# A change to a kernel

A Trainium2 kernel in Tile. Each change is traced through the code before it is run; then its result is given, and at the end why.

## The inputs

From the reference program:

~~~python
D_MODEL = 1024
BATCH = 1
SEQ = 512
DEPTH = 2
HEAD_DIM = 64
SWA_Q_HEADS = 8
SWA_KV_HEADS = 2
SWA_G = SWA_Q_HEADS // SWA_KV_HEADS
DSA_Q_HEADS = 8
DSA_KV_HEADS = 1
DSA_G = DSA_Q_HEADS // DSA_KV_HEADS
IDX_HEADS = 8
IDX_DIM = 32
TOPK_MAX = 256
WINDOW = 128
BLOCK = 128
ROPE_THETA = 10000.0
PLE_DIM = 256
MIX_WIDTH = (SWA_Q_HEADS + DSA_Q_HEADS) * HEAD_DIM
D_FF = -(-(8 * D_MODEL) // (3 * 256)) * 256
DN_ALPHA = (2 * DEPTH) ** 0.25
DN_BETA = (8 * DEPTH) ** -0.25
LN_EPS = 1e-5
NEG = -1e30
IN_SIZES = (SWA_Q_HEADS * HEAD_DIM, SWA_KV_HEADS * HEAD_DIM, SWA_KV_HEADS * HEAD_DIM,
            DSA_Q_HEADS * HEAD_DIM, DSA_KV_HEADS * HEAD_DIM, DSA_KV_HEADS * HEAD_DIM,
            IDX_HEADS * IDX_DIM, IDX_DIM, IDX_HEADS)
IN_COLS = sum(IN_SIZES)
kernel_name = "hymba_swa_sink_dsa_deepnorm_ple"
_drawn_inputs = setup_inputs
def setup_inputs(seed: int = 0) -> dict:
    key = jax.random.key(seed)
    ks = jax.random.split(key, 20)
    nrm = lambda k, shape, scale: jax.random.normal(k, shape, jnp.float32) * scale
    L = DEPTH
    offs = jax.random.randint(ks[2], (BATCH, 1), 0, 1024)
    positions = (offs + jnp.arange(SEQ)[None, :]).astype(jnp.int32)
    return {
        "x": nrm(ks[0], (BATCH, SEQ, D_MODEL), 1.0),
        "p": nrm(ks[1], (DEPTH, BATCH, SEQ, PLE_DIM), 1.0),
        "positions": positions,
        "ln_in_g": 1.0 + nrm(ks[3], (D_MODEL,), 0.02),
        "ln_in_b": nrm(ks[4], (D_MODEL,), 0.02),
        "w_in": nrm(ks[5], (L, D_MODEL, IN_COLS), D_MODEL ** -0.5),
        "attn_sinks": nrm(ks[6], (L, SWA_Q_HEADS), 0.5),
        "idx_k_g": 1.0 + nrm(ks[7], (L, IDX_DIM), 0.02),
        "idx_k_b": nrm(ks[8], (L, IDX_DIM), 0.02),
        "w_o": nrm(ks[9], (L, MIX_WIDTH, D_MODEL), DN_BETA * MIX_WIDTH ** -0.5),
        "ln1_g": 1.0 + nrm(ks[10], (L, D_MODEL), 0.02),
        "ln1_b": nrm(ks[11], (L, D_MODEL), 0.02),
        "w_gu": nrm(ks[12], (L, D_MODEL, 2 * D_FF), D_MODEL ** -0.5),
        "w_down": nrm(ks[13], (L, D_FF, D_MODEL), DN_BETA * D_FF ** -0.5),
        "w_pg": nrm(ks[14], (L, D_MODEL, D_MODEL), D_MODEL ** -0.5),
        "w_pp": nrm(ks[15], (L, PLE_DIM, D_MODEL), DN_BETA * PLE_DIM ** -0.5),
        "ln2_g": 1.0 + nrm(ks[16], (L, D_MODEL), 0.02),
        "ln2_b": nrm(ks[17], (L, D_MODEL), 0.02),
    }
def setup_inputs(seed=0):
    import zlib
    import numpy as np
    out = dict(_drawn_inputs(seed))
    spreads = {}
    factors = {'ln_in_g': 2.79, 'attn_sinks': 22.689, 'idx_k_g': 8.0, 'idx_k_b': 8.0, 'ln_in_b': 2.898}
    for name, (base, spread) in spreads.items():
        noise = np.random.default_rng([zlib.crc32(name.encode()), seed]).standard_normal(out[name].shape)
        drawn = base * np.exp(spread * noise) if base else spread * noise
        out[name] = __import__('jax').numpy.asarray(drawn.astype(out[name].dtype))
    for name, factor in factors.items():
        out[name] = (out[name] * factor).astype(out[name].dtype)
    return out
~~~

## The kernel

This version passes the check below. Parts that the changes do not touch are left out, as marked.

~~~python
import math
from contextlib import ExitStack, nullcontext
import numpy as np
import concourse.bass as bass
import concourse.tile as tile
from concourse import mybir
from concourse._compat import with_exitstack
F32 = mybir.dt.float32
F32R = mybir.dt.float32r
BF16 = mybir.dt.bfloat16
I32 = mybir.dt.int32
AF = mybir.ActivationFunctionType
OP = mybir.AluOpType
L = 2
S = 512
D = 1024
NT = S // 128
KT = D // 128
HD = 64
NH = 8
IH = 8
ID = 32
TOPK = 128
FF = 2816
PD = 256
EPS = 1e-5
ALPHA = (2 * L) ** 0.25
NEG = -1e30
TAKEN = -3e38
THETA = 10000.0
QA, KA, QB, KB, QI, NIN = 0, 512, 768, 1280, 1408, 1704
NSLOT, NTMP = 28, 12
D_GI, D_KI, D_K, D_Q, AHEAD = 9.0, 13.0, 8.0, 18.0, 2
IDX_PACE, NSTART, R_MAIN, R_TOP = 1.5, 2, 0.75, 0.001
LAG = dict(a=1, b=2)
QS = [("a", 0), ("a", 1), ("b", 0), ("b", 1)]
class Order:
    def __init__(self):
        self.now = 0.0
        self.held = []
    def later(self, delay, fn):
        self.held.append((self.now + delay, fn))
    def tick(self, cost):
        self.now += cost
        while self.held and self.held[0][0] <= self.now:
            self.held.pop(0)[1]()
    def flush(self):
        while self.held:
            self.held.pop(0)[1]()
    def run(self, *streams, credit=True):
        live = [[0.0, n, g, r] for n, (g, r) in enumerate(streams)]
        waited = set()
        while live:
            live.sort(key=lambda e: e[:2])
            for e in live:
                try:
                    c = next(e[2])
                except StopIteration:
                    live.remove(e)
                    break
                if c is None:
                    waited.add(e[1])
                else:
                    c, pace = c if isinstance(c, tuple) else (c, c)
                    if e[1] in waited and not credit:
                        e[0] = max([e[0]] + [o[0] for o in live if o[1] not in waited])
                    waited.discard(e[1])
                    e[0] += pace / e[3]
                    self.tick(c)
                    break
            else:
                assert self.held, "every stream waits"
                self.held.pop(0)[1]()
@with_exitstack
def hybrid_kernel(ctx: ExitStack, tc: tile.TileContext, x, p, positions, ln_in_g, ln_in_b, w_in,
                  attn_sinks, idx_k_g, idx_k_b, w_o, ln1_g, ln1_b, w_gu, w_down, w_pg, w_pp,
                  ln2_g, ln2_b, inv_freq, out):
    nc = tc.nc
    PE, V, A, G, SP = nc.tensor, nc.vector, nc.scalar, nc.gpsimd, nc.sync
    const = ctx.enter_context(tc.tile_pool(name="const", bufs=1))
    wst = ctx.enter_context(tc.tile_pool(name="wst", bufs=3))
    wsp = ctx.enter_context(tc.tile_pool(name="wsp", bufs=5))
    slots = ctx.enter_context(tc.tile_pool(name="slots", bufs=NSLOT))
    tmp = ctx.enter_context(tc.tile_pool(name="tmp", bufs=NTMP))
    small = ctx.enter_context(tc.tile_pool(name="small", bufs=4))
    psum = ctx.enter_context(tc.tile_pool(name="psum", bufs=1, space=bass.MemoryType.PSUM))
    order = Order()
    def bank(tag, bufs, dt=F32):
        return psum.tile([128, 512], dt, name="bank", tag="bank", bufs=8)
    def acc():
        return bank("acc", 4)
    def slot(dt=F32R):
        return slots.tile([128, 512], dt, name="slot", tag="slot")
    def t2k(dt=F32):
        return tmp.tile([128, 512], dt, name="t2k", tag="t2k")
    def sm(n, name):
        return small.tile([128, n], F32, name=name, tag=name)
    def bcast_row(dst, src_ap, off, n):
        return SP.dma_start(dst, bass.AP(tensor=src_ap.tensor, offset=src_ap.offset + off, ap=[[0, 128], [1, n]]))
    posi = const.tile([128, NT], I32, name="posi")
    invf = const.tile([128, 48], F32, name="invf")
    posf = const.tile([128, NT], F32, name="posf")
    sink = const.tile([128, L, NH], F32, name="sink")
    nsink = const.tile([128, L, NH], F32, name="nsink")
    ikg = const.tile([128, L, ID], F32, name="ikg")
    ikb = const.tile([128, L, ID], F32, name="ikb")
    fh = const.tile([128, KT, S], F32R, name="fh")
    fl = const.tile([128, KT, S], F32R, name="fl")
    xt = []
    for t in range(NT):
        xt.append(const.tile([128, D], F32, name=f"x{t}"))
    idf = const.tile([128, 128], F32, name="idf")
    idr = const.tile([128, 128], F32R, name="idr")
    def load_x(t):
        for c in (slice(0, 512), slice(512, D)) if t == 0 else (slice(0, D),):
            SP.dma_start(xt[t][:, c], x[0, t * 128:(t + 1) * 128, c])
    gb4 = t2k()
    for i, row in enumerate((ln_in_g, ln_in_b)):
        SP.dma_start(gb4[2 * i:2 * i + 2], bass.AP(tensor=row.tensor, offset=row.offset, ap=[[512, 2], [1, 512]]))
    load_x(0)
    A.dma_start(posi, bass.AP(tensor=positions.tensor, offset=positions.offset, ap=[[1, 128], [128, NT]]))
    A.dma_start(invf, bass.AP(tensor=inv_freq.tensor, offset=inv_freq.offset, ap=[[0, 128], [1, 48]]))
    gb = {}
    def load_gb(key, g_ap, b_ap, off):
        g_t = const.tile([128, D], F32, name="lng", tag="lng")
        b_t = const.tile([128, D], F32, name="lnb", tag="lnb")
        for dst, src in ((g_t, g_ap), (b_t, b_ap)):
            tc.keep_in_program_order(bcast_row(dst, src, off, D))
        gb[key] = (g_t, b_t)
    wq = []
    def plan(a, *cols, extra=False):
        wq.append((a, cols, extra))
    def rows(w, k, a, c0, c1):
        return w[k * 128:(k + a) * 128, c0:c1]
    def plan_down(w, f):
        wq.append(("raw", w, f))
        for name in ("11", "t1", "21", "t2", "22", "t3", "t4"):
            wq.append(("op", name, name == "t4"))
    GROUPS = ((0, 1), (2, 3), (4, 5), (6, 7), (8, 9), (10,))
    for l in range(L):
        for k, a in ((0, 3), (3, 3), (6, 2)):
            plan(a, rows(w_in[l], k, a, QI, NIN))
        for c in (QA, QA + 256, KA, QB, QB + 256):
            if c == KA:
                for k in range(0, KT, 2):
                    plan(2, rows(w_in[l], k, 2, KA, KA + 256), rows(w_in[l], k, 2, KB, KB + 128))
                continue
            for k in range(0, KT, 4):
                plan(4, rows(w_in[l], k, 4, c, c + 256), extra="halves")
        for k0 in (0, 4):
            for h in range(2):
                for k in range(k0, k0 + 4, 2):
                    plan(2, rows(w_o[l], k, 2, h * 512, (h + 1) * 512))
        for fs in GROUPS:
            for f in fs:
                for c in (f * 256, FF + f * 256):
                    for k in range(0, KT, 4):
                        plan(4, rows(w_gu[l], k, 4, c, c + 256))
            if len(fs) == 2:
                plan_down(w_down[l], fs[0])
            else:
                for h in range(2):
                    plan(2, rows(w_down[l], 2 * fs[0], 2, h * 512, (h + 1) * 512))
        for h in range(2):
            for k in range(0, KT, 2):
                plan(2, rows(w_pg[l], k, 2, h * 512, (h + 1) * 512), extra=h == 1)
            plan(2, rows(w_pp[l], 0, 2, h * 512, (h + 1) * 512), extra=h == 1)
    wst_live, w_live = {}, {}
    W_AHEAD, ST_AHEAD = 5, 3
    X_AT = {1: 1, 3: 2, 4: 3}
    wpos = dict(dma=0, split=0, use=0, room=W_AHEAD)
    quarter = {}
    def w_dma(i):
        if wq[i][0] == "op":
            return
        if wq[i][0] == "raw":
            _, w, f = wq[i]
            for q in ("11", "12", "21", "22"):
                h = int(q[1]) - 1
                quarter[q] = [slot(F32) for _ in range(2)]
                for j in range(2):
                    r = (2 * (f + j) + int(q[0]) - 1) * 128
                    SP.dma_start(quarter[q][j], w[r:r + 128, h * 512:(h + 1) * 512])
            return
        a, cols, _ = wq[i]
        n = sum(ap.shape[1] for ap in cols)
        st = wst.tile([128, 1024], F32, name="wst", tag="wst")
        sv = st[:, :a * n].rearrange("p (a n) -> p a n", a=a)
        o = 0
        for ap in cols:
            SP.dma_start(sv[:, :, o:o + ap.shape[1]], ap.rearrange("(a p) n -> p a n", p=128))
            o += ap.shape[1]
        wst_live[i] = st
        if i in X_AT:
            load_x(X_AT[i])
    def w_split(i):
        if wq[i][0] == "raw":
            return
        if wq[i][0] == "op":
            src = quarter[wq[i][1]]
            wpos["room"] -= 1
            w = wsp.tile([128, 2, 1024], F32R, name="wsp", tag="wsp")
            w = w.rearrange("p s (a n) -> p s a n", a=2)
            for j in range(2):
                A.copy(w[:, 0, j], src[j])
                G.tensor_tensor(w[:, 1, j], src[j], w[:, 0, j], OP.subtract)
            if wq[i][1] == "11":
                quarter["t4"] = src
            if wq[i][1] == "t1":
                with tc.issue_after(quarter["after"]):
# ... lines 211 to 216 left out
        st = wst_live.pop(i)
        if extra is True:
            w = [[slot()[:, :n] for _ in range(a)] for _ in range(2)]
            for k in range(a):
                A.copy(w[0][k], st[:, k * n:(k + 1) * n])
                V.tensor_tensor(w[1][k], st[:, k * n:(k + 1) * n], w[0][k], OP.subtract)
            w_live[i] = w
        elif extra == "halves":
            wpos["room"] -= 1
            w = wsp.tile([128, 2, 1024], F32R, name="wsp", tag="wsp")
            src = st.rearrange("p (m h i) -> p m h i", m=16, h=2)
            dst = [w[:, r].rearrange("p (h m i) -> p m h i", h=2, m=16) for r in range(2)]
            A.copy(dst[0], src)
            G.tensor_tensor(dst[1], src, dst[0], OP.subtract)
            w_live[i] = [[[w[:, r, h * 512 + k * 128:h * 512 + (k + 1) * 128] for h in range(2)]
                          for k in range(a)] for r in range(2)]
        else:
            wpos["room"] -= 1
            w = wsp.tile([128, 2, 1024], F32R, name="wsp", tag="wsp")
            A.copy(w[:, 0, :a * n], st[:, :a * n])
            G.tensor_tensor(w[:, 1, :a * n], st[:, :a * n], w[:, 0, :a * n], OP.subtract)
            w = w[:, :, :a * n].rearrange("p s (a n) -> p s a n", a=a)
            w_live[i] = [[w[:, r, k] for k in range(a)] for r in range(2)]
    def w_sums(after):
        q = quarter
        q["after"] = after
        q["t1"], q["t2"] = ([t2k() for _ in range(2)] for _ in range(2))
        with tc.issue_after(after):
            for j in range(2):
                V.tensor_tensor(q["t1"][j], q["12"][j], q["11"][j], OP.subtract)
                V.tensor_tensor(q["t2"][j], q["22"][j], q["t1"][j], OP.subtract)
                V.tensor_tensor(q["12"][j], q["22"][j], q["12"][j], OP.subtract)
        q["t3"] = q["12"]
    def w_pump():
        while True:
            go = False
            staged = sum(e[0] != "op" for e in wq[wpos["split"]:wpos["dma"]])
            if wpos["dma"] < len(wq) and staged < ST_AHEAD:
                w_dma(wpos["dma"])
                wpos["dma"] += 1
                go = True
            i = wpos["split"]
            if i < wpos["dma"] and (wpos["room"] or wq[i][0] == "raw" or wq[i][2] is True and wq[i][0] != "op"):
                w_split(i)
                wpos["split"] += 1
                go = True
            if not go:
                return
    def w_take():
        i = wpos["use"]
        if wq[i][0] == "raw":
            i += 1
        wpos["use"] = i + 1
        assert i in w_live, (i, wpos)
        return w_live.pop(i)
    def w_rel():
        wpos["room"] += 1
        w_pump()
    def mm3(o, sh, sl, mh, ml, start, stop, again=False):
        PE.matmul(o, sh, mh, start=start, stop=False, skip_group_check=again)
        PE.matmul(o, sh, ml, start=False, stop=False, skip_group_check=again)
        PE.matmul(o, sl, mh, start=False, stop=stop, skip_group_check=again)
    jp = const.tile([128, 128], I32, name="jp")
    G.iota(jp, pattern=[[1, 128]], base=0, channel_multiplier=-1)
    V.tensor_scalar(idf, jp, 0.0, None, op0=OP.is_equal)
    V.tensor_copy(idr, idf)
    causal = const.tile([128, S], F32, name="causal")
    G.memset(causal[:, :S - 128], 0.0)
    V.tensor_scalar(causal[:, S - 128:], jp, 0.0, NEG, op0=OP.is_gt, op1=OP.mult)
    win = const.tile([128, 256], F32, name="win")
# ... lines 287 to 289 left out
    for i in range(4):
        ps = bank("gb", 4)
        PE.matmul(ps, idf[:4, i, None].to_broadcast([4, 128]), gb4[:4], start=True, stop=True)
        gb_in.append(ps)
    def tok(t):
        return slice(t * 128, (t + 1) * 128)
    def rstd_of(var, n=1, of=1):
# ... lines 297 to 302 left out
        for _ in range(3):
# ... lines 304 to 309 left out
    def ln_stats(t, h):
        if h == 0:
            stats[t] = small.tile([128, 2, 6], F32, name="bst", tag="bst")
        V.bn_stats(stats[t][:, h, :], xt[t][:, h * 512:(h + 1) * 512])
    def squares(t, nm):
        var = sm(1, "lnvar")
        last["squares"] = A.activation(t2k().bitcast(BF16), xt[t], AF.Square, bias=nm, accum_out=var).ins
        return var
    def ln_in_sums(t):
        total, mean = sm(1, "lnsum1"), sm(1, "lnm")
        A.activation(t2k().bitcast(BF16), xt[t], AF.Copy, accum_out=total)
        A.mul(mean, total, -1.0 / D)
        stats[t] = mean, squares(t, mean)
# ... lines 323 to 358 left out
    def behind(ins, fn):
        def f(*args):
            with tc.issue_after(ins):
                fn(*args)
        return f
    def to_features(t):
        ts = slice(t * 128, (t + 1) * 128)
        for j in range(KT // 4):
            ps = bank("tp", 2)
            for i in range(4):
                k = 4 * j + i
                PE.transpose(ps[:, i * 128:(i + 1) * 128], xt[t][:, k * 128:(k + 1) * 128], idf)
            pv = ps.rearrange("p (a n) -> p a n", a=4)
            last["copy"] = A.copy(fh[:, 4 * j:4 * j + 4, ts], pv).ins
            V.tensor_tensor(fl[:, 4 * j:4 * j + 4, ts], pv, fh[:, 4 * j:4 * j + 4, ts], OP.subtract)
    G.tensor_copy(posf, posi)
    tab64 = const.tile([128, NT, 2, 64], F32, name="tab64")
    tab32 = const.tile([128, NT, 2, 32], F32, name="tab32")
    def split_bits(v, bits):
        e = math.floor(math.log2(abs(v)))
        q = 2.0 ** (e - bits + 1)
        return math.floor(v / q) * q
    def rotary():
# ... lines 382 to 387 left out
        for period, bits, terms in ((2 * math.pi * 4096, 7, 6), (2 * math.pi, 11, 4)):
# ... lines 389 to 400 left out
            if bits == 7:
                yield
            for pr in products:
                G.tensor_tensor(ang[:, :n], pr, ang[:, :n], OP.add)
# ... lines 405 to 410 left out
        G.tensor_scalar(kk[:, :n], kk[:, :n], -2.0, 1.0, op0=OP.mult, op1=OP.add)
        s3 = aa[:, :n].rearrange("p (t f) -> p t f", t=NT)
        c3 = kk[:, :n].rearrange("p (t f) -> p t f", t=NT)
        for tab, f0, h in ((tab64, 0, 32), (tab32, 32, 16)):
            A.copy(tab[:, :, 0, :h], c3[:, :, f0:f0 + h])
            A.copy(tab[:, :, 0, h:], c3[:, :, f0:f0 + h])
            A.copy(tab[:, :, 1, :h], s3[:, :, f0:f0 + h])
            G.tensor_scalar(tab[:, :, 1, h:], s3[:, :, f0:f0 + h], -1.0, 1.0, op0=OP.mult, op1=OP.mult)
    w_pump()
# ... lines 420 to 425 left out
    bcast_row(sink.rearrange("p a b -> p (a b)"), attn_sinks, 0, L * NH)
    def rope(src, t, n, d, hi, lo, dup, each=False, top=None):
        h = d // 2
        tab = tab64 if d == 64 else tab32
        tab = tab[:, t:t + n] if each else tab[:, t, None].to_broadcast([128, n, 2, d])
        t12 = t2k()[:, :2 * n * d].rearrange("p (n c d) -> p n c d", n=n, c=2)
        V.tensor_tensor(t12, src[:, :, None].to_broadcast([128, n, 2, d]), tab, OP.mult)
        t1, t2 = t12[:, :, 0], t12[:, :, 1]
        G.tensor_tensor(t1.rearrange("p n (u i) -> p n u i", u=2), t1.rearrange("p n (u i) -> p n u i", u=2),
                        t2.rearrange("p n (u i) -> p n u i", u=2)[:, :, ::-1], OP.add)
        s = t1 if dup == 1 else t1[:, :, None, :].to_broadcast([128, n, dup, d])
        (top or A.copy)(hi, s)
        G.tensor_tensor(lo, s, hi, OP.subtract)
    def turn(dst, src, n):
        ps = bank("tp", 2, F32R)
        for i in range(n):
            PE.transpose(ps[:, i * 128:(i + 1) * 128], src[:, i * 128:(i + 1) * 128], idr)
        A.copy(dst, ps[:, :n * 128])
    ALL = ((0, 1), (2, 3))
    TAIL = ((0,), (1,), (2,), (3,))
    def from_f(t, k):
        return fh[:, k, tok(t)], fl[:, k, tok(t)]
    def take(n):
        return [w_take() for _ in range(n)]
    def project(ws, n, blocks, lhs, done, rel=0):
        ks = [(i, r, len(w[0])) for i, w in enumerate(ws) for r in range(len(w[0]))]
        ps = [acc() for _ in blocks]
        for k, (i, r, a) in enumerate(ks):
            for o, t in zip(ps, blocks):
                mm3(o[:, :n], *lhs(t, k), ws[i][0][r], ws[i][1][r], k == 0, k == len(ks) - 1)
            if i < rel and r == a - 1:
                w_rel()
            yield 3 * len(blocks) * 0.218 * n / 512
        for o, t in zip(ps, blocks):
            done(t, o)
    for l in range(L):
        kT = {(c, s): slot() for c in range(3) for s in range(2)}
        kiT = slot()
        qiT, qT, work, wi, vt, ma = {}, {}, {}, {}, {}, {}
        ready = set()
        kin, kmv, turned, wide = {}, {}, [], []
        def gi_out(t, ps):
# ... lines 468 to 477 left out
            if t > 0:
                wi[t] = small.tile([128, IH], F32, name="wi", tag="wi", bufs=4)
                V.tensor_scalar(wi[t], ps[:, 288:296], IH ** -0.5 * ID ** -0.5, None, op0=OP.mult)
                qs = [slot(), slot()]
                r1 = ps[:, :256].rearrange("p (n d) -> p n d", n=IH)
                for j in range(2):
                    qv = qs[j].rearrange("p (n u s d) -> p n u s d", n=4, u=2, s=2)
                    rope(r1[:, 4 * j:4 * j + 4], t, 4, ID, qv[:, :, :, 0], qv[:, :, :, 1], 2, top=G.tensor_copy)
            if u == 1:
# ... lines 487 to 489 left out
                for i in range(2):
                    V.scalar_tensor_tensor(kn[:, i], kn[:, i], rs[:, i:i + 1], ikb[:, l], op0=OP.mult, op1=OP.add)
                ks = slot()
                iv = ks[:, :256].rearrange("p (t s u d) -> p t s u d", t=2, s=2, u=2)
                rope(kn, t0, 2, ID, iv[:, :, 0], iv[:, :, 1], 2, each=True, top=G.tensor_copy)
            def turns():
                if u == 1:
                    turn(kiT[:, t0 * 128:(t + 1) * 128], ks, 2)
                    ready.add(("ki", t0))
                for j, q in enumerate(qs):
                    qiT[t, j] = slot()
                    turn(qiT[t, j], q, 4)
                ready.add(("i", t))
                order.tick(0.6)
            order.later(D_GI if t < NT - 1 else D_KI, turns)
        def kv_out(t, ps):
            vt[t] = slot(F32)
            kss = []
            for c0, n, o in ((0, 2, 0), (2, 1, 256)):
                ks = slot()
                kv = ks[:, :n * 256].rearrange("p (n s u d) -> p n s u d", n=n, s=2, u=2)
                rope(ps[:, o:o + n * 64].rearrange("p (n d) -> p n d", n=n), t, n, HD, kv[:, :, 0], kv[:, :, 1], 2)
                A.copy(vt[t][:, c0 * 64:(c0 + n) * 64], ps[:, o + n * 64:o + 2 * n * 64])
                kss.append((c0, n, ks))
            def turns():
                for c0, n, ks in kss:
                    pt = bank("tp", 2, F32R)
                    for i in range(2 * n):
                        PE.transpose(pt[:, i * 128:(i + 1) * 128], ks[:, i * 128:(i + 1) * 128], idr)
                    for i in range(2 * n):
                        A.copy(kT[c0 + i // 2, i % 2][:, tok(t)], pt[:, i * 128:(i + 1) * 128])
                ready.add(("k", t))
                order.tick(0.4)
            order.later(D_K, turns)
        def wide_tables():
            for i in range(2):
                wide.append(t2k())
                A.copy(wide[i].rearrange("p (t n i) -> p t n i", t=NT, n=4),
                       tab64[:, :, i, None, :32].to_broadcast([128, NT, 4, 32]))
        def turned_tables():
            cs = const.tile([128, D], F32, name="lng", tag="lng")
            for i in range(2):
                ps = bank("tp", 2)
                for t in range(NT):
                    PE.transpose(ps[:, tok(t)], wide[i][:, tok(t)], idf)
                A.copy(cs[:, i * 512:(i + 1) * 512], ps)
            return cs[:, :512], cs[:, 512:]
        def q_out(kind, g, ps):
            cos, sin = turned
            m = [t2k() for _ in range(4)]
            for i, (u, tab) in enumerate(((0, cos), (1, sin), (1, cos), (0, sin))):
                V.tensor_tensor(m[i], ps[u], tab, OP.mult)
            qf, qh = ([slot(dt) for _ in range(4)] for dt in (F32, F32R))
            for u, op in ((0, OP.subtract), (1, OP.add)):
                o, hi = m[2 * u:2 * u + 2]
                G.tensor_tensor(o, o, hi, op)
                A.copy(hi.bitcast(F32R), o)
                G.tensor_tensor(o, o, hi, OP.subtract)
                for r, src in enumerate((hi, o)):
                    d = slice(r * 64 + u * 32, r * 64 + u * 32 + 32)
                    for j in range(4):
                        SP.dma_start(qf[j][d], src[j * 32:(j + 1) * 32])
            for j in range(4):
                A.copy(qh[j], qf[j])
            qT[kind, g] = qh
            def landed():
                for t in range(NT):
                    ready.add((kind, t, g))
            order.later(D_Q, landed)
        def wait(*keys):
            while not all(k in ready for k in keys):
                yield None
        def index():
            for t in range(1, NT):
                yield from wait(("i", t), *[("ki", b) for b in range(0, t + 1, 2)])
                nk = (t + 1) * 128
                work[t] = const.tile([128, nk], F32, name=f"work{t}", tag=f"work{t}")
                for h in range(IH):
                    ps = bank("sc", 2)
                    PE.matmul(ps[:, :nk], qiT[t, h // 4][:, (h % 4) * 128:(h % 4 + 1) * 128], kiT[:, :nk],
                              start=True, stop=True)
                    A.activation(ps[:, :nk], ps[:, :nk], AF.Relu)
                    V.scalar_tensor_tensor(work[t], ps[:, :nk], wi[t][:, h:h + 1],
                                           causal[:, S - nk:] if h == 0 else work[t], op0=OP.mult, op1=OP.add)
                    yield 0.22 * nk / 512, IDX_PACE
                ready.add(("w", t))
        def topk():
            for t in range(1, NT):
                yield from wait(("w", t))
                w = work[t]
                for _ in range(TOPK // 8):
                    m8 = sm(8, "m8")
                    V.max(m8, w)
                    V.match_replace(w, m8, w, TAKEN)
                    yield 1e-3
                V.tensor_scalar(w, w, TAKEN / 2, NEG, op0=OP.is_gt, op1=OP.mult)
                ready.add(("s", t))
        def scores(kind, t, g, st):
            if kind == "a":
                k0, nk, c = max(0, t - 1) * 128, (256 if t else 128), g
                mask = win if t else win[:, 128:]
                yield from wait((kind, t, g), *[("k", b) for b in range(max(2, t + 1))])
            else:
                k0, nk, c = 0, (t + 1) * 128, 2
                yield from wait((kind, t, g), *[("k", b) for b in range(max(2, t + 1))], *[("s", t)] * (t > 0))
                mask = work[t] if t else causal[:, S - 128:]
            nn = max(nk, 256)
            per = 512 // nn
            ng, sums = sm(4, "ng"), sm(4, "sums")
            es = []
            for j in range(4):
                if j % per == 0:
                    ps, e = bank("sc", 2), t2k()
                o = j % per * nn
                for s in range(2):
                    PE.matmul(ps[:, o:o + nn], qT[kind, g][j][:, tok(t)], kT[c, s][:, k0:k0 + nn],
                              start=(s == 0), stop=(s == 1))
                es.append(e[:, o:o + nk])
                far = nsink[:, l, 4 * g + j:4 * g + j + 1] if kind == "a" else 3e38
                V.tensor_tensor_reduce(es[j], ps[:, o:o + nk], mask, -HD ** -0.5, far, op0=OP.add, op1=OP.min,
                                       accum_out=ng[:, j:j + 1])
                yield 0.44 * nn / 512
            for j in range(4):
                A.activation(es[j], es[j], AF.Exp, bias=ng[:, j:j + 1], scale=-1.0, accum_out=sums[:, j:j + 1])
            if kind == "a":
                ek = sm(4, "ek")
                G.tensor_tensor(ek, sink[:, l, 4 * g:4 * g + 4], ng, OP.add)
                A.activation(ek, ek, AF.Exp)
                G.tensor_tensor(sums, sums, ek, OP.add)
            V.reciprocal(sums, sums)
            st.extend([es, sums, k0 // 128, nk // 128])
        def values(kind, t, g, st):
            es, sums, b0, nb = st
            c = g if kind == "a" else 2
            rb = small.tile([128, 256], F32, name="rb", tag="rb", bufs=3)
            G.tensor_copy(rb.rearrange("p (j d) -> p j d", j=4), sums[:, :, None].to_broadcast([128, 4, 64]))
            both = acc()
            o = both[:, :256].rearrange("p (a n) -> p a n", a=2)
            st.extend([both, rb])
            pts = {}
            lag, cost = LAG[kind], 0.45
            if kind == "b":
                yield from wait("x read")
            def pv(b):
                for u in range(2):
                    PE.matmul(o[u * 64:(u + 1) * 64], vt[b0 + b][:, c * 64:(c + 1) * 64], pts[b][:, u],
                              start=b == 0, stop=b == nb - 1)
            for b in range(nb):
                ps = bank("tp", 2)
                for j in range(4):
                    PE.transpose(ps[:, j * 128:(j + 1) * 128], es[j][:, b * 128:(b + 1) * 128], idf)
                pt = t2k()
                A.copy(pt, ps)
                pts[b] = pt.rearrange("p (a u n) -> p u a n", a=2, u=2)
                yield 0.44
                if b >= lag:
                    pv(b - lag)
                    yield cost
            for b in range(max(0, nb - lag), nb):
                pv(b)
                yield cost
        def scaled(kind, t, g, st):
            both, rb = st[-2:]
            o, pr = (both[:, i * 256:(i + 1) * 256].rearrange("p (a n) -> p a n", a=2) for i in range(2))
            yield 0.0
            for a in range(2):
                PE.transpose(pr[:, a], rb[:, a * 128:(a + 1) * 128], idf)
            tt = t2k()
            rr, of = (tt[:, i * 256:(i + 1) * 256].rearrange("p (a n) -> p a n", a=2) for i in range(2))
            A.copy(rr, pr)
            yield 0.22
            V.tensor_tensor(of, o, rr, OP.mult)
            if kind == "a":
                m = ma[t, g] = slot().rearrange("p (s a n) -> p s a n", s=2, a=2)
                hi, lo = m[:, 0], m[:, 1]
            else:
                k = 4 + 2 * g
                hi, lo = fh[:, k:k + 2, tok(t)], fl[:, k:k + 2, tok(t)]
            A.copy(hi, of)
            G.tensor_tensor(lo, of, hi, OP.subtract)
            ready.add(("m" + kind, t, g))
        units = [(kind, t, g) for kind in "ab" for t in range(NT) for g in range(2)]
        def attention():
            st = {}
            for i in range(len(units) + AHEAD + 1):
                gs = []
                if i < len(units):
                    st[i] = []
                    gs.append(scores(*units[i], st[i]))
                if AHEAD <= i < len(units) + AHEAD:
                    gs.append(values(*units[i - AHEAD], st[i - AHEAD]))
                if i > AHEAD:
                    gs.append(scaled(*units[i - AHEAD - 1], st.pop(i - AHEAD - 1)))
                while gs:
                    none = True
                    for g in list(gs):
                        try:
                            c = next(g)
                        except StopIteration:
                            gs.remove(g)
                            none = False
                            continue
                        if c is not None:
                            none = False
                            yield c
                    if none:
                        yield None
        def res_out(h, scale, norm=None, stat=False):
            c = slice(h * 512, (h + 1) * 512)
            def f(t, ps):
                if stat:
                    if h == 0:
                        stats[t] = sm(2, "lnsum")
                    V.tensor_tensor_reduce(xt[t][:, c], ps, xt[t][:, c], 1.0, 0.0, op0=OP.add, op1=OP.add,
                                           accum_out=stats[t][:, h:h + 1])
                elif scale is None:
                    V.tensor_tensor(xt[t][:, c], ps, xt[t][:, c], OP.add)
                else:
                    V.scalar_tensor_tensor(xt[t][:, c], xt[t][:, c], scale, ps, op0=OP.mult, op1=OP.add)
                if norm is not None:
                    ln_sums(t, stats.pop(t), norm)
            return f
        def from_ma(t, k):
            m = ma[t, k // 2]
            return m[:, 0, k % 2], m[:, 1, k % 2]
        def queries(kind, g):
            ps = [acc(), acc()]
            for k in range(KT):
                if k % 4 == 0:
                    w = w_take()
                for u in range(2):
                    mm3(ps[u], w[0][k % 4][u], w[1][k % 4][u], fh[:, k], fl[:, k], k == 0, k == KT - 1)
                if k % 4 == 3:
                    w_rel()
                yield 6 * 0.227
            q_out(kind, g, ps)
        def start():
            ws = take(3)
            for t in range(NT):
                if l == 0 or t == 3:
                    to_features(t)
                    yield 0.9
                if l == 0 and t == 0:
                    with tc.issue_after(last["copy"]):
                        ln_in_sums(2)
                    ln_in_sums(3)
                    for _ in table:
                        pass
                if l == 0 and t + 1 < NT:
                    ln_in(t + 1)
                done = gi_out
                if l == 0 and t + 1 < NT:
                    done = behind(last["norm"], gi_out)
                if l == 0 and t == 2:
                    with tc.issue_after(last["norm"]):
                        V.tensor_scalar(nsink, sink, -1.0, None, op0=OP.mult)
                yield from project(ws, 296, (t,), from_f, done, 3 * (t == 3))
                if t == 1:
                    wide_tables()
            turned.extend(turned_tables())
            for q in QS[:NSTART]:
                yield from queries(*q)
            ws = take(4)
            for b in ALL:
                yield from project(ws, 384, b, from_f, kv_out, 4 * (b is ALL[-1]))
        def rest():
            for q in QS[NSTART:]:
                yield from queries(*q)
            load_gb(("1", l), ln1_g, ln1_b, l * D)
            ready.add("x read")
            wo = [take(2), take(2)]
            for b in ALL:
                yield from wait(*[("ma", t, g) for t in b for g in range(2)])
                for h in range(2):
                    yield from project(wo[h], 512, b, from_ma, res_out(h, ALPHA), 2 * (b is ALL[-1]))
        order.run((start(), 1.0), (index(), 1.0), credit=False)
        order.run((rest(), R_MAIN), (attention(), 1.0), (topk(), R_TOP))
        order.flush()
        wo = [take(2), take(2)]
        def last_o():
            for b in TAIL:
                for h in range(2):
                    one = project(wo[h], 512, b, lambda t, k: from_f(t, k + 4),
                                  res_out(h, None, ("1", l) if h == 1 else None, True), 2 * (b is TAIL[-1]))
                    for k, c in enumerate(one):
                        yield c
                        if b is TAIL[-1] and k == 1:
                            to_features(h)
        order.run((last_o(), 1.0))
        load_gb(("2", l), ln2_g, ln2_b, l * D)
        def gate_up(first, made):
            ps = {}
            ws = take(4)
            def product(j, f, k, r):
                wh, wl = (ws[2 * j + k // 4][s][k % 4][:, f * 128:(f + 1) * 128] for s in range(2))
                mm3(ps[j, f][:, r], wh, wl, fh[:, k, r], fl[:, k, r], k == 0, k == KT - 1)
            def finish(f):
                a = t2k()
                A.activation(a, ps[0, f], AF.Silu)
                V.tensor_tensor(a, ps[1, f], a, OP.mult)
                made(f, a)
            if first:
                for j in range(2):
                    ps[j, 0], ps[j, 1] = acc(), acc()
                    for k in range(KT):
                        for f in range(2):
                            product(j, f, k, slice(0, 256))
                    to_features(2 + j)
            r = slice(256, 512) if first else slice(0, 512)
            for f in range(2):
                if (0, f) not in ps:
                    ps[0, f] = acc()
            for k in range(KT):
                for f in range(2):
                    product(0, f, k, r)
                if k % 4 == 3:
                    w_rel()
            for f in range(2):
                if (1, f) not in ps:
                    ps[1, f] = acc()
                for k in range(KT):
                    product(1, f, k, r)
                    if f == 1 and k % 4 == 3:
                        w_rel()
                finish(f)
        def parts(src, pair=None):
            h = pair or [slot()[:, :src.shape[1]] for _ in range(2)]
            A.copy(h[0], src)
            end = V.tensor_tensor(h[1], src, h[0], OP.subtract)
            return h, end.ins
        def factors(r):
            lo, hi = slice(0, 256), slice(256, 512)
            def made(f, a):
                r[f] = a
                if f == 0:
                    a11 = slot()
                    r["11"], _ = parts(a[:, lo], [a11[:, lo], a11[:, hi]])
                    r["q"] = t2k()
# ... lines 828 to 830 left out
                q1, q2 = t2k(), r.pop("q")
                s12 = [slot(), slot()]
                V.tensor_tensor(q1[:, lo], e[:, hi], o[:, hi], OP.add)
                r["s1"], _ = parts(q1[:, lo], [p[:, lo] for p in s12])
# ... lines 835 to 838 left out
                s34, r["end"] = parts(q2)
                for name, src, c in (("12", odd, lo), ("22", odd, hi), ("s3", s34, lo), ("s4", s34, hi)):
                    r[name] = [p[:, c] for p in src]
            return made
        def down(hs, first):
            seen = set()
            def add(half, h, ps):
                for u in range(2):
                    t = 2 * half + u
                    res_out(h, ALPHA if first and (t, h) not in seen else None)(t, ps[u])
                    seen.add((t, h))
            def product(left, w, ps, fs, new, stop):
                for u in range(2):
                    c = slice(u * 128, (u + 1) * 128)
                    for f in fs:
                        sh, sl = hs[f][left]
                        mm3(ps[u], sh[:, c], sl[:, c], w[0][f], w[1][f], new and f == 0, stop and f == 1, True)
            pa, pc, pb = ([acc(), acc()] for _ in range(3))
            three = tuple(zip(("11", "s1", "12"), take(3), (pa, pc, pb), ((0, 0), (1, 1), (0, 0))))
            for f in range(2):
                for left, w, ps, out in three:
                    product(left, w, ps, (f,), True, True)
                    if f == 1:
                        w_rel()
                        add(*out, ps)
            for left, ps, out in (("s2", pa, (0, 1)), ("s4", pc, (0, 1)), ("s3", pa, (1, 1)), ("22", pa, (1, 0))):
                w = w_take()
                product(left, w, ps, (0, 1), False, True)
                w_rel()
                add(*out, ps)
        for gi, fs in enumerate(GROUPS):
            hs = []
            for f in fs:
# ... lines 872 to 878 left out
                if gi == 1 and f == fs[0]:
                    pT = {}
                    for k in range(2):
                        ps = bank("tp", 2)
                        for t in range(NT):
                            o = t % 2 * 256 + k * 128
                            PE.transpose(ps[:, tok(t)], pin[t // 2][:, o:o + 128], idf)
                        pT[k] = [slot(), slot()]
                        A.copy(pT[k][0], ps)
                        V.tensor_tensor(pT[k][1], ps, pT[k][0], OP.subtract)
            if gi == 0:
                pin = [slot(F32), slot(F32)]
                for i in range(2):
                    SP.dma_start(pin[i].rearrange("p (t n) -> p t n", t=2),
                                 p[l, 0, i * 256:(i + 1) * 256].rearrange("(t p) n -> p t n", p=128))
            if len(fs) == 2:
                down(hs, gi == 0)
                continue
            for h in range(2):
                ps = [acc() for _ in range(NT)]
# ... lines 899 to 945 left out
_INS = ["x", "p", "positions", "ln_in_g", "ln_in_b", "w_in", "attn_sinks", "idx_k_g", "idx_k_b", "w_o",
        "ln1_g", "ln1_b", "w_gu", "w_down", "w_pg", "w_pp", "ln2_g", "ln2_b"]
def kernel(**inputs):
# ... lines 949 to 955 left out
    for name, a in ins + [("inv_freq", inv)]:
        arrays[f"in_{name}_dram"] = a
        args.append(nc.dram_tensor(f"in_{name}_dram", a.shape, mybir.dt.from_np(a.dtype), kind="ExternalInput").ap())
    o = nc.dram_tensor("out_0_dram", (1, S, D), F32, kind="ExternalOutput").ap()
# ... lines 960 to 964 left out
~~~

## The check

Each version is built for the chip and then run in the instruction-level simulator with its race detector on. The run must end, and the outputs must be finite and agree with the reference within bounds. A version can fail by a data race, a semaphore race, a deadlock, NaN or inf, wrong values, a read of memory that it has not written, or a refusal by the build. The simulator fills memory that was never written with NaN and refuses most reads of bytes that still belong to an earlier tile. Tile gives a tile its slot at its first write; tiles of one tag take their slots in the order in which the code first writes them, while other ready work may be reordered; a deadlock over slots is found when the kernel is built.

## Change 1, to the kernel above

~~~diff
--- before.py
+++ after.py
@@ -30,7 +30,7 @@
 THETA = 10000.0
 QA, KA, QB, KB, QI, NIN = 0, 512, 768, 1280, 1408, 1704
 NSLOT, NTMP = 28, 12
-D_GI, D_KI, D_K, D_Q, AHEAD = 9.0, 13.0, 8.0, 18.0, 2
+D_GI, D_KI, D_K, D_Q, AHEAD = 9.0, 13.0, 8.0, 14.0, 2
 IDX_PACE, NSTART, R_MAIN, R_TOP = 1.5, 2, 0.75, 0.001
 LAG = dict(a=1, b=2)
 QS = [("a", 0), ("a", 1), ("b", 0), ("b", 1)]
@@ -83,6 +83,7 @@
     slots = ctx.enter_context(tc.tile_pool(name="slots", bufs=NSLOT))
     tmp = ctx.enter_context(tc.tile_pool(name="tmp", bufs=NTMP))
     small = ctx.enter_context(tc.tile_pool(name="small", bufs=4))
+    dram = ctx.enter_context(tc.tile_pool(name="dram", bufs=1, space=bass.MemoryType.DRAM))
     psum = ctx.enter_context(tc.tile_pool(name="psum", bufs=1, space=bass.MemoryType.PSUM))
     order = Order()
     def bank(tag, bufs, dt=F32):
@@ -140,11 +141,9 @@
     for l in range(L):
         for k, a in ((0, 3), (3, 3), (6, 2)):
             plan(a, rows(w_in[l], k, a, QI, NIN))
-        for c in (QA, QA + 256, KA, QB, QB + 256):
-            if c == KA:
-                for k in range(0, KT, 2):
-                    plan(2, rows(w_in[l], k, 2, KA, KA + 256), rows(w_in[l], k, 2, KB, KB + 128))
-                continue
+        for k in range(0, KT, 2):
+            plan(2, rows(w_in[l], k, 2, KA, KA + 256), rows(w_in[l], k, 2, KB, KB + 128))
+        for c in (QA, QA + 256, QB, QB + 256):
             for k in range(0, KT, 4):
                 plan(4, rows(w_in[l], k, 4, c, c + 256), extra="halves")
         for k0 in (0, 4):
@@ -539,19 +538,21 @@
             m = [t2k() for _ in range(4)]
             for i, (u, tab) in enumerate(((0, cos), (1, sin), (1, cos), (0, sin))):
                 V.tensor_tensor(m[i], ps[u], tab, OP.mult)
-            qf, qh = ([slot(dt) for _ in range(4)] for dt in (F32, F32R))
+            wpos["room"] -= 1
+            qf = wsp.tile([128, 4, 512], F32, name="qf", tag="wsp")
+            kept = dram.tile([4, 4, 32, 512], F32, name="kept", tag="kept", bufs=4)
             for u, op in ((0, OP.subtract), (1, OP.add)):
                 o, hi = m[2 * u:2 * u + 2]
                 G.tensor_tensor(o, o, hi, op)
                 A.copy(hi.bitcast(F32R), o)
                 G.tensor_tensor(o, o, hi, OP.subtract)
                 for r, src in enumerate((hi, o)):
-                    d = slice(r * 64 + u * 32, r * 64 + u * 32 + 32)
-                    for j in range(4):
-                        SP.dma_start(qf[j][d], src[j * 32:(j + 1) * 32])
-            for j in range(4):
-                A.copy(qh[j], qf[j])
-            qT[kind, g] = qh
+                    SP.dma_start(kept[2 * r + u].rearrange("j p n -> (j p) n"), src)
+                    SP.dma_start(qf[(2 * r + u) * 32:(2 * r + u + 1) * 32], kept[2 * r + u].rearrange("j p n -> p j n"))
+            for t in range(NT):
+                qT[kind, t, g] = slot()
+                A.copy(qT[kind, t, g].rearrange("p (j n) -> p j n", j=4), qf[:, :, tok(t)])
+            w_rel()
             def landed():
                 for t in range(NT):
                     ready.add((kind, t, g))
@@ -602,7 +603,7 @@
                     ps, e = bank("sc", 2), t2k()
                 o = j % per * nn
                 for s in range(2):
-                    PE.matmul(ps[:, o:o + nn], qT[kind, g][j][:, tok(t)], kT[c, s][:, k0:k0 + nn],
+                    PE.matmul(ps[:, o:o + nn], qT[kind, t, g][:, j * 128:(j + 1) * 128], kT[c, s][:, k0:k0 + nn],
                               start=(s == 0), stop=(s == 1))
                 es.append(e[:, o:o + nk])
                 far = nsink[:, l, 4 * g + j:4 * g + j + 1] if kind == "a" else 3e38
@@ -746,12 +747,12 @@
                 yield from project(ws, 296, (t,), from_f, done, 3 * (t == 3))
                 if t == 1:
                     wide_tables()
+            ws = take(4)
+            for b in ALL:
+                yield from project(ws, 384, b, from_f, kv_out, 4 * (b is ALL[-1]))
             turned.extend(turned_tables())
             for q in QS[:NSTART]:
                 yield from queries(*q)
-            ws = take(4)
-            for b in ALL:
-                yield from project(ws, 384, b, from_f, kv_out, 4 * (b is ALL[-1]))
         def rest():
             for q in QS[NSTART:]:
                 yield from queries(*q)
~~~

### Trace

1. Hunks, in order.
   - `D_Q` goes 18 → 14.
   - A DRAM pool `dram` is added.
   - The weight plan puts four K/V items (a=2, 384 columns) ahead of the eight query items.
   - `q_out` drops `qf` (4 slots) and `qh` (4 slots). It takes `qf` [128,4,512] F32 under tag `wsp` with `wpos["room"] -= 1`, a DRAM tile `kept` [4,4,32,512] (bufs=4), four `slot()` tiles `qT[kind, t, g]`, and ends with `w_rel()`.
   - `scores` reads `qT[kind, t, g][:, j*128:(j+1)*128]`.
   - `start()` takes and projects K/V before `turned_tables()` and the first queries.

2. Does the plan still match use? The plan is gi 3, K/V 4, then QA, QA+256, QB, QB+256 at two items each (KT=8, step 4). `start()` does `take(3)`, then `take(4)`, then two `queries` of two takes each. `rest()` takes the other four. Thus 3+4+8 = 15 items, and then `w_o`. K/V items have 2·384 = 768 columns, within 1024. The indices of `w_take` agree.

3. `D_Q` only sets when `landed` adds keys at trace time. In `scores` the wait is on `(kind, t, g)`, added only after `q_out` has traced all four `qT` copies, so every key exists when read.

4. The DRAM round trip. `src` is [128,512]. `kept[2 * r + u]` is [4,32,512] flattened to (j p)=128 rows, the same shape. The reader takes it as p j n = [32,4,512] into `qf[(2r+u)*32 : +32]`, also [32,4,512]. The old partition start was r·64+u·32, which equals (2r+u)·32. All four (r,u) pairs cover partitions 0–127, so no byte of `qf` is left unwritten. The Trainium skill's DMA page says two DMAs on one queue are not ordered by it and that the reader must wait on the first one's semaphore. `kept` is a pool tile, so its write-then-read pair is tracked and gets that wait. The SBUF side steps partitions in dim 0 only.

5. The copies into `qT`. The source `qf[:, :, tok(t)]` is [128,4,128], and the destination is 512 columns viewed as p j n with n=128. Column j·128+n holds head j, token t·128+n. `scores` takes `[:, j * 128:(j + 1) * 128]`, the same numbers as the old `qT[kind, g][j][:, tok(t)]`. The operand is F32R in a [128,128] slice. Values stay right.

6. Space: `qf` is 4·512·4 = 8192 bytes per partition. An ordinary `wsp` tile is 2·1024·4 = 8192. The pool does not grow.

7. Persistent query slots are still 4 per (kind, g), now released per t, and the four temporary ones are gone. Demand on the 28 slots falls.

8. The moved K/V block. `wide_tables()` still runs after t=1, and its two `t2k` tiles now live over the K/V projection too. That leaves 10 of 12 for `rope`, whose `t12` is short-lived. `turned_tables()` still precedes every `q_out`, and `load_gb(("1", l))`, which reuses tag `lng`, still follows the last. No reader is stranded here.

9. Is a `wsp` buffer free for `qf`? The pool has bufs=5, and `W_AHEAD` = 5. `w_pump` loops until neither a load nor a split is possible, so ordinary items bring `room` to 0. `queries` does `w_rel()` at k=3 and k=7. Each adds 1, and the pump at once splits another item, giving 0 again. Then `q_out` runs with `room` 0 and makes it −1. No pump runs before its own `w_rel()` restores 0. The counter therefore never refuses `qf`: it is a sixth claimed tile on five buffers, and its first DMA must wait for a release by matmuls traced later.

10. First trip, (a,0). At `q_out`, five tiles are claimed: a1's two, b0's two and b1's first. `qf` needs a1's first weight tile to be released after its k=0..3 products. Those need `fh`, `fl` and accumulators, which are first written at k=0 immediately after `q_out` returns. None reads the first `qf` or `qT[a,·,0]`. Once they are scheduled the buffer is free, so this trip resolves, with a delay.

11. Middle trips. (a,1) waits for b0's first tile. (b,0) has claimed b1's two tiles and the first three `w_o` tiles, and waits for b1's k=0..3 products. These also begin directly after the preceding `q_out` and do not read its result. Both resolve.

12. Last trip, (b,1). Its k=7 `w_rel()` releases its second tile and splits one more. The five claimed tiles are now `w_o` items 0–4, four with k0=0 and the first with k0=4. All have their `A.copy` first writes before `qf`'s. No query weights remain, so `qf` of (b,1) must wait for one of these five.

13. Who releases them? `rest()` has `wo = [take(2), take(2)]` and runs `project(wo[h], 512, b, from_ma, ...)` for b=(0,1) and (2,3). All four tiles are read again in the second pass, which reads `ma[3, 1]` through `from_ma`. Item 4 is first used in `last_o`, later still. So products of the pass on blocks (2,3) must come first, and that pass is traced only after `ma[3, 1]`: items 1 and 3 are read with `ma[t, 1]`, items 0 and 2 only with `ma[t, 0]`.

14. Could `ma[3, 1]` be made without (b,1)'s queries? Its own scores use only kind a. The order of `attention()` matters: units 0–7 are kind a, unit 8 is (b,0,0), and unit 9 is (b,0,1). With `AHEAD` = 2, `scaled` of unit 7 = (a,3,1) is created at i=10, after the `while gs` loop of i=9 has exhausted `scores` of unit 9. That one waits for `("b", 0, 1)`, added only after `q_out("b", 1)`.

15. Might the scheduler run `scaled` of unit 7 ahead of `scores` of unit 9 anyway? `scores` first-writes `e` = `t2k()` with `V.tensor_tensor_reduce` on the product from `qT["b", 0, 1]`. `scaled` of unit 7 later first-writes `tt` = `t2k()`. Both have tag `t2k`, whose tiles are first written in code order. `bank("sc", 2)` likewise shares tag `bank` with all accumulators. So `tt`, hence `ma[3, 1]`, cannot precede `e`.

16. The ring, for items 1 and 3: `qf`(b,1) first write → release of a `w_o` tile → `project` on blocks (2,3) → `ma[3, 1]` → `tt` of unit 7 → `e` of unit 9 → `qT["b", 0, 1]` → `qf`(b,1); for the others it runs from the accumulators of `project`, traced later, over tag `bank` to the `ps` of unit 9 and so to `qT["b", 0, 1]`. The old `qf` used `slots` and had no edge to `w_o`. A different timing does not break this: the five claims follow from the pump's count, and the rest from code order. Left-out parts of `w_split` do not affect these ordinary items, whose claim is printed in the `else` branch.

17. Weighing: layout, data and DRAM ordering hold. The slot cycle at layer 0's fourth query group is forced by printed lines and is met while the build assigns slots, before any value is computed. The forecast is a deadlock. The remaining doubt is whether the pump really stands at zero room there.

Verdict before the run: it deadlocks (chance of passing: 10 in 100).

### Result

The version deadlocked.

~~~text
DeadlockException: Deadlock detected!
Tile wst_2413 (needed by I-2414, InstDMACopy from kernel.py::190) is waiting for a slot of tag 'wst' (without tag= or offset=, a tile's tag is its name) of pool 'wst' (bufs=3); all of that tag's slots are held by wst_1298, wst_1782, wst_1854.
Tile qf_1870 (needed by I-1876, InstDMACopy from kernel.py::551) is waiting for a slot of tag 'wsp' of pool 'wsp' (bufs=5); all of that tag's slots are held by wsp_1137, wsp_1245, wsp_1295, wsp_1779, wsp_1851.
If the tiles on a line above must be live at the same time, raise bufs= for their tag or give some of them another tag.
  line 961, in kernel: with tile.TileContext(nc, schedule_with_timeline_sim=True) as tc:
~~~

## Trying a fix

Steps 12 to 16 found this fault. The message's `qf_1870` matches the `qf` of (b,1), and the five `wsp` holders match the `w_o` items 0 to 4. `wst_2413` queues behind it. The query's last freed place must pass to `qf`, not to the pump.

~~~diff
--- before.py
+++ after.py
@@ -539,5 +539,4 @@
             for i, (u, tab) in enumerate(((0, cos), (1, sin), (1, cos), (0, sin))):
                 V.tensor_tensor(m[i], ps[u], tab, OP.mult)
-            wpos["room"] -= 1
             qf = wsp.tile([128, 4, 512], F32, name="qf", tag="wsp")
             kept = dram.tile([4, 4, 32, 512], F32, name="kept", tag="kept", bufs=4)
@@ -721,5 +720,5 @@
                 for u in range(2):
                     mm3(ps[u], w[0][k % 4][u], w[1][k % 4][u], fh[:, k], fl[:, k], k == 0, k == KT - 1)
-                if k % 4 == 3:
+                if k == 3:
                     w_rel()
                 yield 6 * 0.227
~~~

At each `q_out` four weight tiles stay claimed, and `qf` inherits the place of the query's second weight tile, whose products are already traced. `w_rel()` after the `qT` copies returns it once, so the count balances and the next `w_take` still finds its item. Space does not grow. What remains is a fault hidden behind this one: a slot or `t2k` shortage in the moved order, or the untested DRAM trip. Slots count about 25 of 28 at (b,1), so passing is likely. Chance of passing: 77 in 100.

The patched version passed the check.

The run confirms that the build now finds a slot for every tile and that the values agree; it does not settle which holder was which weight, and the patched version was not run on a chip. For the check the patch cures the fault: four weights and `qf` fit five buffers. It gives up one prefetched weight split, which now comes after the `qT` copies are traced. The forecast's 25 of 28 slots stays an estimate.

## Why change 1 failed

The deciding rule, stated with the check, is that tiles of one tag are first written in code order, so `qf` can only take a buffer whose last reader does not need `qf`. The code's own counter should ensure that, but a decrement from 0 to −1 reserves nothing. Before the change `qf` drew on `slots`, and only weights used tag `wsp`.

On a chip. The build stops while the instructions are being ordered, so no program exists and nothing reaches a chip.

The trace in hindsight. The forecast was right. Steps 9 and 12 to 16 decided it, and they hold: zero room at `q_out`, five `w_o` tiles at (b,1), then the ring. The result bears out the zero room that step 17 doubted, since all five holders are weight tiles. The message names no group; that the fourth is the one stuck rests on the code and on the gaps between the ids, so it is likely. Step 16 mentions left-out `w_split` lines, but the claim is in the printed `else` branch. The patched version keeps the `kept` round trip, so the ordering in step 4 held in the simulator.

To carry over. When a new tile joins a tag whose buffers a prefetch counter hands out, check that at the tile's first write some buffer is free or will be released by readers that do not need the new tile, and follow the last trip, where the prefetched holders may need the new tile's own result.
